# Two-layer transformer with hybrid mixer, stick-breaking attention and gated feed-forward

A Trainium2 kernel in raw Bass, and a series of changes to it. Each change is traced through the code, then its result is given.

The kernel runs sixteen phases of weight products over 256 tokens, each cut into halves of two 128-row weight tiles. The sync queue loads weights into `raw`, ScalarE writes the rounded part `w_hi`, VectorE the remainder `w_lo`, and the PE adds three products per tile into `acc`; `hi_ready`, `lo_ready` and `products_done` guard a ring of four slots. VectorE evacuates finished chunks, and from the first `out` phase on, results needed with features on the partitions are transposed in 32 × 32 blocks into `folded`, stored to DRAM and reloaded by the Pool queue into one of two halves of `spread`. In the `qkv` phase four iterations of four heads form logits and attention weights in numbered slots laid between the halves. Semaphore counts alone order the engines.

## The inputs

The reference program's inputs, by name, type and shape:

~~~text
x: float32 [1, 256, 2048]
mixer_norm_w: float32 [2, 2048]
ffn_norm_w: float32 [2, 2048]
w_ffn_gate: float32 [2, 2048, 5632]
w_ffn_up: float32 [2, 2048, 5632]
w_ffn_down: float32 [2, 5632, 2048]
hyb_w_in: float32 [1, 2048, 3584]
hyb_q_norm_w: float32 [1, 64]
hyb_k_norm_w: float32 [1, 64]
hyb_sinks: float32 [1, 16]
hyb_gate_norm_w: float32 [1, 8, 128]
hyb_w_spatial: float32 [1, 8, 128, 128]
hyb_b_spatial: float32 [1, 8, 128]
hyb_w_out: float32 [1, 2048, 2048]
sb_w_qkv: float32 [1, 2048, 6144]
sb_w_out: float32 [1, 2048, 2048]
~~~

## The kernel

This version passes the check below. Parts that the changes do not touch are left out, as marked.

~~~python
from contextlib import ExitStack
import numpy as np
import concourse.bass as bass
import concourse.mybir as mybir
from concourse.alu_op_type import AluOpType as ALU
F32 = mybir.dt.float32
F32R = mybir.dt.float32r
ACTF = mybir.ActivationFunctionType
AX = mybir.AxisListType
P = 128
SEQ = 256
D = 2048
TT = SEQ // P
KT = D // P
CH = 512
FFN = 5632
FK = FFN // P
EPS = 1e-6
A_DIM, A_HEADS, A_KV = 64, 16, 4
A_PER = A_HEADS // A_KV
A_W, A_KVW = A_HEADS * A_DIM, A_KV * A_DIM
CHUNK = 64
B_GROUPS, B_DIM = 8, 128
B_W = B_GROUPS * B_DIM
C_DIM, C_HEADS = 128, 16
GRP = CH // P
BLK = 32
QUARTERS = P // BLK
PARTS = [4, 4, 3]
FEED_FORWARD = [ph for n, part in enumerate(PARTS) for ph in (("up", part, 2, KT, n), ("down", 1, D // CH, 4 * part, n))]
PHASES = [
    ("in", 1, 7, KT, 0), ("out", 1, D // CH, KT, 0), *FEED_FORWARD,
    ("qkv", 4, 3, KT, 0), ("out", 1, D // CH, KT, 0), *FEED_FORWARD,
]
LAYER1 = len(PHASES) // 2
RING = 4
UNIT = 4
XT_PIECES = [0, 2, 4, 6, 8, 12, KT]
PIECE_AT = {0: 0, 1: 1, 2: 2, 3: 3, 4: 4, 6: 5}
WARM_UP = 14
AHEAD = 2
FOLD_LAG = 6
Z_LAG = 6
class Half:
    def __init__(self, index, s, c, k0, last_k):
        self.index, self.s, self.c, self.k0 = index, s, c, k0
        self.unit, self.part = index // 2, index % 2
        self.slot, self.raw_slot = index % RING, index // 2 % RING
        self.opens, self.closes = k0 == 0, k0 + 2 == last_k
class Iteration:
    def __init__(self, ph, i, base, chunk0):
        self.ph, self.i, self.base = ph, i, base
        units = [(c, k) for c in range(ph.chunks) for k in range(0, ph.tiles, UNIT)]
        self.paired = ph.name in ("out", "down") or ph.name in ("up", "qkv") and i == 0 and ph.part == 0
        if self.paired:
            late = ph.tiles - UNIT
            units = ([(c, k) for c in range(2) for k in range(0, late, UNIT)] + [(0, late), (1, late)] + units[2 * ph.tiles // UNIT:])
        self.halves = [Half(base + 2 * u + q, 2 * u + q, c, k + 2 * q, ph.tiles) for u, (c, k) in enumerate(units) for q in range(2)]
        self.slots = len(self.halves)
        self.ends = [max(h.s for h in self.halves if h.c == c) + 1 for c in range(ph.chunks)]
        self.chunk0 = chunk0
    def last_half(self, c):
        return self.base + self.ends[c] - 1
    def pair(self, c):
        return (self.chunk0 + c) % 2
    def fold_at(self, c):
        return self.ends[c] + (2 if self.paired and c == 1 and self.ph.name != "up" else 0)
    def z_at(self):
        return self.fold_at(1) + Z_LAG
class Phase:
    def __init__(self, n, sums, taken):
        self.n = n
        self.name, self.count, self.chunks, self.tiles, self.part = PHASES[n]
        self.layer = 0 if n < LAYER1 else 1
        self.hidden0 = sum(PARTS[:self.part])
        self.adds = self.name in ("out", "down")
        self.renews = self.name == "out" or self.name == "down" and self.part == len(PARTS) - 1 and n < len(PHASES) - 1
        self.before, self.rows0, self.up0, self.read0, self.turn0, self.fold0 = sums
        self.turns = {"in": 23, "qkv": 2}.get(self.name, 0)
        self.folds = {"up": 1, "qkv": 2}[self.name] * self.count if self.name in ("up", "qkv") else self.chunks if self.renews else 0
        self.iterations = []
        for i in range(self.count):
            self.iterations.append(Iteration(self, i, taken[0], taken[1]))
            taken[0] += self.iterations[-1].slots
            taken[1] += self.chunks
    def chunk(self, i, c):
        return self.read0 + i * self.chunks + c
    def turn(self, i, k=0):
        return self.turn0 + i * self.turns + k
    def fold(self, i):
        return self.fold0 + i
def make_phases():
    out, sums, taken = [], [0] * 6, [0, 0]
    for n in range(len(PHASES)):
        ph = Phase(n, tuple(sums), taken)
        out.append(ph)
        for k, more in enumerate((ph.adds, ph.renews, ph.count if ph.name == "up" else 0, 0 if ph.adds else ph.count * ph.chunks,
                                  ph.count * ph.turns, ph.folds)):
            sums[k] += int(more)
    return out
PH = make_phases()
ITERATIONS = [it for ph in PH for it in ph.iterations]
HALVES = [(it, h) for it in ITERATIONS for h in it.halves]
CHUNKS = [(it, c) for it in ITERATIONS for c in range(it.ph.chunks)]
FOLDS = [(it.ph.name != "qkv", it.i) for it in ITERATIONS if it.ph.folds
         for c in ([1] if it.ph.name == "up" else range(2) if it.ph.name == "qkv" else range(it.ph.chunks))]
def splits(F):
    return sum(split for split, _ in FOLDS[:F])
def running(g):
    return [(it, g - it.base) for it in ITERATIONS if 0 <= g - it.base < it.slots + 16]
BLOCKS = 2 * A_KV
BLOCK0 = 22
IN_END = PH[0].iterations[0].slots
def block_start(n):
    return BLOCK0 + 4 * n
IN_TURNS = sorted(
# ... lines 117 to 120 left out
IN_TURN = {name: k for k, (_, name) in enumerate(IN_TURNS)}
ROOT = {name: n for n, name in enumerate(["x", "k", "q0", "q1", "g0", "g1", "ffn0", "mix1", "ffn1"])}
SLOPES = [float(np.float32(2.0 ** (-8.0 * (h + 1) / A_HEADS))) for h in range(A_HEADS)]
def roots_per(name):
    return {"x": TT, "k": TT * A_KV, "q0": TT * 8, "q1": TT * 8, "g0": TT * GRP, "g1": TT * GRP}.get(name, TT)
LOG_EXP_SET = 6
RENEWALS = [(1, "ffn0"), (2, "mix1"), (3, "ffn1")]
RESIDUALS = sum(ph.name in ("out", "down") for ph in PH)
def residual_of(ph):
    return (ph.before, *(RENEWALS[ph.rows0] if ph.renews else (None, None)))
def diagonal(ap):
    return ap.rearrange("p (b k) -> p b k", b=3)[:, 0:3:2, :]
def build(nc, x, xT, normw, w_gate, w_up, w_down, w_in, qkw, sinks, gnw, ws, bs, w_out0, w_qkv, w_out1,
          ident, dist, tri, strict, out):
    es = ExitStack()
    with es:
        def sem(name):
            return es.enter_context(nc.semaphore(name))
        def sb(name, shape, dt=F32, ctx=None):
            return (ctx or es).enter_context(nc.sbuf_tensor(name, shape, dt))
# ... lines 141 to 174 left out
        with ExitStack() as c0:
# ... lines 176 to 183 left out
            with ExitStack() as c1:
                xT_raw = sb("xT_raw", [P, KT, SEQ], F32, c1)
            att = sb("att", [P, 2, A_PER * SEQ], F32, c0)
            gs = sb("gs", [P, TT, CH], F32, c0)
            us = sb("us", [P, TT, CH], F32, c0)
            pT = sb("pT", [P, 2, CH], F32, c0)
        with ExitStack() as c2:
            hid = sb("hid", [P, TT, CH], F32, c2)
        with ExitStack() as c3:
            qk1 = sb("qk1", [P, 2, TT, CH], F32, c3)
            v1 = sb("v1", [P, TT, CH], F32, c3)
            kT1 = sb("kT1", [P, GRP, SEQ], F32, c3)
            zs = sb("zs", [P, 2, 2, 3 * P], F32, c3)
            soft = sb("soft", [P, 2, 2, 3 * P], F32, c3)
            soft_hi = sb("soft_hi", [P, 2, 2, 3 * P], F32R, c3)
            soft_lo = sb("soft_lo", [P, 2, 2, 3 * P], F32R, c3)
            work = sb("work", [P, 2, 2, 3 * P], F32, c3)
        acc = es.enter_context(nc.psum_tensor("acc", [P, 2, TT, CH], F32))
        turn = es.enter_context(nc.psum_tensor("turn", [P, 2 * CH], F32))
        zb = es.enter_context(nc.psum_tensor("zb", [P, 2 * CH], F32))
        xt_squares = [kv[:, :, :].rearrange("p a b -> p (a b)"), k2[:, :, :, :, :].rearrange("p a b c d -> p (a b c d)"),
# ... lines 205 to 230 left out
        logits_done, logits_read = sem("logits_done"), sem("logits_read")
        top_ready, exp_done, p_ready = sem("top_ready"), sem("exp_done"), sem("p_ready")
        g_gelu, g_ready = sem("g_gelu"), sem("g_ready")
        u_gelu, mix_ready = sem("u_gelu"), sem("mix_ready")
        silu_done = sem("silu_done")
        z_done, z_copied, z_abs, z_exp, z_log = (sem(n) for n in ("z_done", "z_copied", "z_abs", "z_exp", "z_log"))
        soft_made, soft_ready, soft_rounded, soft_split = (sem(n) for n in ("soft_made", "soft_ready", "soft_rounded", "soft_split"))
        sum_done, diff_ready = sem("sum_done"), sem("diff_ready")
        masks_rounded = sem("masks_rounded")
        k1_copied = sem("k1_copied")
        w_exp, w_ready = sem("w_exp"), sem("w_ready")
        stored, last_stored = sem("stored"), sem("last_stored")
        SMALL = [(ident_sb[:], ident), (tri_sb[:], tri), (strict_sb[:], strict), (dist_sb[:], dist),
                 (sinks_sb[:], sinks), (bs_sb[:], bs), (qkw_sb[:, 0:2], qkw), (gnw_sb[:], gnw),
                 (wsT[0:CHUNK], ws[0:CHUNK]), (wsT[CHUNK:P, :, CHUNK:P], ws[CHUNK:P, :, CHUNK:P])]
        def f32(ap):
            return ap.bitcast(F32)
        def lhs(ph):
            return (m_hi, m_lo) if ph.name in ("out", "down") else (xT_hi, xT_lo)
        u_col, g_col = A_W + 2 * A_KVW, A_W + 2 * A_KVW + B_W
        IN_COLS = [A_W, 0, CH, g_col, u_col, g_col + CH, u_col + CH]
# ... lines 252 to 261 left out
        def evacuated(it, c, tt):
            ph = it.ph
            if ph.adds:
                return x_added, 2 * (ph.before * (D // CH) + c) + tt + 1
            return acc_read, 2 * ph.chunk(it.i, c) + tt + 1
        blocks = nc.dram_tensor("blocks", (TT, P, CH), F32, kind="Internal").ap()
        def by_tile(ap):
            return ap.rearrange("p k (a t) -> p k a t", t=BLK)
        def spread_tiles(F):
            return spread[:, F % 2, :, :, :].rearrange("p t q (k b) -> p k (t q) b", k=GRP)
        block = es.enter_context(nc.Block())
        @block.sync
        def _(sp):
            def load_x(piece):
                k0, k1 = XT_PIECES[piece:piece + 2]
                sp.dma_start(xT_raw[:, k0:k1, :], xT[:, k0:k1, :]).then_inc(xt_landed[piece], 16)
            def unit(it, h):
                ph, u = it.ph, h.unit
# ... lines 280 to 289 left out
                if u >= RING:
                    sp.wait_ge(lo_ready, 2 * (u - RING) + 2)
                sp.dma_start(raw[:, h.raw_slot, :, :], src).then_inc(raw_landed[h.raw_slot], 16)
            for it, h in HALVES:
# ... lines 294 to 300 left out
        def _(pool):
            nc.gpsimd.memset(ones_sb[:], 1.0).then_inc(cleared, 1)
            pool.wait_ge(cleared, 1)
            nc.gpsimd.memset(wsT[CHUNK:P, :, 0:CHUNK], 0.0).then_inc(cleared, 1)
            pool.wait_ge(hi_ready, 9)
            for dst, src in SMALL:
                pool.dma_start(dst, src).then_inc(small_landed, 16)
            def bounce(F):
                pool.wait_ge(fold_done, F + 1)
                pool.dma_start(blocks.rearrange("t p n -> p t n"), folded[:, :, :]).then_inc(fold_out, 16)
                pool.wait_ge(fold_out, 16 * F + 16)
                if F >= 2:
                    split, g = FOLDS[F - 2]
                    if split:
                        pool.wait_ge(fold_lo, splits(F - 2) + 1)
                    else:
                        pool.wait_ge(z_done, 2 * g + 2)
                for b in range(QUARTERS):
                    pool.dma_start(spread[b * BLK:(b + 1) * BLK, F % 2, :, :, :].rearrange("j t a r -> j (t a) r"),
                                   blocks[:, :, b * P:(b + 1) * P].rearrange("t (a j) r -> j (t a) r", a=QUARTERS)).then_inc(fold_landed, 16)
                pool.wait_ge(fold_landed, 16 * QUARTERS * (F + 1))
            for F in range(len(FOLDS)):
                bounce(F)
            base = 2 * (D // CH) * (RESIDUALS - 1)
            for c in range(D // CH - 1):
                pool.wait_ge(x_added, base + 2 * c + 2)
                pool.dma_start(out.rearrange("(t p) d -> p t d", p=P)[:, :, c * CH:(c + 1) * CH],
                               x_sb[:, :, c * CH:(c + 1) * CH]).then_inc(stored, 16)
            pool.wait_ge(stored, 16 * (D // CH - 1))
        @block.scalar
        def _(act):
            loaded = [None]
            def log_and_exp():
                if loaded[0] != LOG_EXP_SET:
                    act.add_instruction(mybir.InstLoadActFuncSet(name=nc.get_next_instruction_name(), ins=[], outs=[],
                                                                 engine=mybir.EngineType.Activation, act_func_set_id=LOG_EXP_SET))
                loaded[0] = LOG_EXP_SET
            def other_table():
                loaded[0] = None
            act.dma_start(normw_sb[:], normw).then_inc(nw_landed, 16)
            log_and_exp()
            def half(it, h):
                if h.index in PIECE_AT:
                    piece = PIECE_AT[h.index]
                    act.wait_ge(xt_landed[piece], 16)
                    if piece == 0:
                        act.wait_ge(nw_landed, 16)
                    for k in range(*XT_PIECES[piece:piece + 2]):
                        ins = nc.scalar.activation(xT_hi[:, k, :], xT_raw[:, k, :], ACTF.Copy, scale=normw_sb[:, 0, k:k + 1])
                    ins.then_inc(xt_hi, 1)
                if h.index in (0, 2):
                    act.wait_ge(first_landed[h.unit], 16)
                elif h.part == 0 or h.index in (1, 3):
                    act.wait_ge(raw_landed[h.raw_slot], 16 * (h.unit // RING + 1))
                if h.index >= RING:
                    act.wait_ge(products_done, 2 * (h.index - RING) + 2)
                nc.scalar.activation(w_hi[:, h.slot, :, :], raw[:, h.raw_slot, 2 * h.part:2 * h.part + 2, :], ACTF.Copy).then_inc(hi_ready, 1)
            def take_hi(K, dst, src, scale=None):
                act.wait_ge(turned, K + 1)
                for n, (d, s) in enumerate(zip(dst, src)):
                    if scale is None:
                        ins = nc.scalar.activation(d, s, ACTF.Copy)
                    else:
                        ins = nc.scalar.activation(d, s, ACTF.Copy, scale=scale[n])
                ins.then_inc(act_took, 1)
            def fold_take_hi(F, dst, src, scale=None):
                act.wait_ge(fold_landed, 16 * QUARTERS * (F + 1))
                for n, (d, s) in enumerate(zip(dst, src)):
                    if scale is None:
                        ins = nc.scalar.activation(d, s, ACTF.Copy)
                    else:
                        ins = nc.scalar.activation(d, s, ACTF.Copy, scale=scale[n])
                ins.then_inc(fold_hi, 1)
            def take_root(name):
                r, n = ROOT[name], roots_per(name)
                log_and_exp()
                act.wait_ge(root_var, r + 1)
                nc.scalar.activation(log[:, 0:n], var[:, 0:n], ACTF.Ln).then_inc(root_log, 1)
                act.wait_ge(root_log, r + 1)
                nc.scalar.activation(root[:, 0:n], log[:, 0:n], ACTF.Exp, scale=-0.5).then_inc(root_y, 1)
            def residual(it, t):
                before, row, name = residual_of(it.ph)
                if row is None:
                    return
                for c in range(it.ph.chunks):
                    if t == it.ends[c]:
                        for tt in range(TT):
                            act.wait_ge(x_added, 2 * (before * (D // CH) + c) + tt + 1)
                            nc.scalar.activation(zb[:, tt * CH:(tt + 1) * CH], x_sb[:, tt, c * CH:(c + 1) * CH], ACTF.Square,
                                                 accum_out=squares[:, tt, c:c + 1]).then_inc(squared, 1)
                    if t == it.fold_at(c) + FOLD_LAG:
                        F = it.ph.fold(c)
# ... lines 393 to 397 left out
            def in_work(t):
                ph = PH[0]
                if 3 <= t <= 6:
                    nc.scalar.activation(xt_squares[t - 3], xT_raw[:, 4 * t - 12:4 * t - 8, :].rearrange("p k t -> p (k t)"),
                                         ACTF.Square).then_inc(xt_squared, 1)
                if t == 9:
                    take_root("x")
                if t == 12:
                    act.wait_ge(acc_read, 2)
                    nc.scalar.activation(sq[:, :, 0:A_KVW], kv[:, :, 0:A_KVW], ACTF.Square).then_inc(a_squared, 1)
                    take_root("k")
                if t == 16:
                    nc.scalar.activation(tri_r[:, :], tri_sb[:, :], ACTF.Copy)
                    nc.scalar.activation(ones_r[:, :], ones_sb[:, :], ACTF.Copy).then_inc(masks_rounded, 1)
                if t == 13:
                    for tt in range(TT):
# ... lines 414 to 417 left out
                if t == 15:
                    act.wait_ge(scale_ready, 1)
                    take_hi(ph.turn(0, IN_TURN["k"]), [kT[:, 0:2, :].rearrange("p h t -> p (h t)")], [turn[:, 0:CH]], [qkw_sb[:, 1:2]])
                for b in range(2):
                    if t == 17 + 8 * b:
                        act.wait_ge(acc_read, 2 * (b + 1) + 2)
                        nc.scalar.activation(sq[:, :, :], qs[:, :, :], ACTF.Square).then_inc(a_squared, 1)
                    if t == 18 + 8 * b:
                        take_root(f"q{b}")
# ... lines 427 to 429 left out
                for b in range(2):
                    o = 16 * b
                    if t == 33 + o:
                        act.wait_ge(acc_read, 2 * (3 + 2 * b) + 2)
                        nc.scalar.activation(gs[:, :, :], gs[:, :, :], ACTF.Gelu_apprx_tanh).then_inc(g_gelu, 1)
                        other_table()
                    if t == 34 + o:
                        act.wait_ge(g_gelu, b + 1)
                        nc.scalar.activation(sq[:, :, :], gs[:, :, :], ACTF.Square).then_inc(a_squared, 1)
                    if t == 35 + o:
                        take_root(f"g{b}")
                    if t == 41 + o:
                        act.wait_ge(acc_read, 2 * (4 + 2 * b) + 2)
                        nc.scalar.activation(us[:, :, :], us[:, :, :], ACTF.Gelu_apprx_tanh).then_inc(u_gelu, 1)
                        other_table()
                    if t == (45, 58)[b]:
                        K = ph.turn(0, IN_TURN[f"gate{b}"])
                        act.wait_ge(turned, K + 1)
                        for g in range(GRP):
                            ins = nc.scalar.activation(sq[:, 1, g * P:(g + 1) * P], turn[:, CH + g * P:CH + (g + 1) * P],
# ... lines 450 to 454 left out
                for n in range(BLOCKS):
                    s, g, T = block_start(n), n // 2, n % 2
                    W = P * (T + 1)
                    if t == s + 2:
                        log_and_exp()
                        act.wait_ge(top_ready, n + 1)
                        for j in range(A_PER):
                            a = att[:, n % 2, j * W:(j + 1) * W]
                            nc.scalar.activation(a, a, ACTF.Exp, bias=neg_top[:, j:j + 1], accum_out=sums[:, j:j + 1])
                        nc.scalar.activation(sink_e[:, :], sink_e[:, :], ACTF.Exp).then_inc(exp_done, 1)
                    if t == s + 5:
                        w = CH if T else CH // 2
# ... lines 467 to 472 left out
            def up_work(it, t):
                ph, i = it.ph, it.i
                if t == it.ends[0] + 1:
                    act.wait_ge(acc_read, 2 * ph.chunk(i, 0) + 2)
                    nc.scalar.activation(hid[:, :, :], hid[:, :, :], ACTF.Silu).then_inc(silu_done, 1)
                    other_table()
                if t == it.fold_at(1) + FOLD_LAG:
                    F = ph.fold(i)
                    fold_take_hi(F, [by_tile(m_hi[:, 4 * i:4 * i + 4, :])], [spread_tiles(F)])
            def qkv_work(it, t):
                ph, g = it.ph, it.i
                zt = it.z_at()
                if t == zt - 1:
                    F = ph.fold(2 * g + 1)
                    act.wait_ge(fold_landed, 16 * QUARTERS * (F + 1))
                    nc.scalar.activation(by_tile(kT1[:, :, :]), spread_tiles(F), ACTF.Copy).then_inc(k1_copied, 1)
                zv = zb[:, :].rearrange("p (h c) -> p h c", h=2)[:, :, 0:3 * P]
                for p in range(2):
                    n = 2 * g + p
                    if t == zt + p:
                        act.wait_ge(z_done, n + 1)
                        nc.scalar.activation(zs[:, p], zv, ACTF.Copy).then_inc(z_copied, 1)
                    if t == zt + 1 + 2 * p:
                        act.wait_ge(z_copied, n + 1)
                        nc.scalar.activation(work[:, p], zs[:, p], ACTF.Abs).then_inc(z_abs, 1)
                    if t == zt + 2 + p:
                        act.wait_ge(z_abs, n + 1)
                        nc.scalar.activation(work[:, p], work[:, p], ACTF.Exp, scale=-1.0).then_inc(z_exp, 1)
                    if t == zt + 2 + 3 * p:
                        act.wait_ge(z_exp, n + 1)
                        nc.scalar.activation(work[:, p], work[:, p], ACTF.Ln, bias=1.0).then_inc(z_log, 1)
                    if t == zt + 4 + 3 * p:
                        act.wait_ge(soft_ready, n + 1)
                        nc.scalar.activation(soft_hi[:, p], soft[:, p], ACTF.Copy).then_inc(soft_rounded, 1)
                    if t == zt + 6 + 3 * p:
                        act.wait_ge(diff_ready, n + 1)
                        nc.scalar.activation(work[:, p], work[:, p], ACTF.Exp).then_inc(w_exp, 1)
                    if t == zt + 8 + 3 * p:
                        take_hi(ph.turn(g, p), [m_hi[:, slice(4 * g + 2 * p, 4 * g + 2 * p + 2), :]],
                                [turn[:, 0:CH].rearrange("p (h t) -> p h t", h=2)])
            def between(it, t):
                if it.ph.name == "in":
                    in_work(t)
                elif it.ph.name == "up":
                    up_work(it, t)
                elif it.ph.name == "qkv":
                    qkv_work(it, t)
                else:
                    residual(it, t)
            for it, h in HALVES:
                half(it, h)
                if h.index == 16:
                    act.dma_start(x_sb[:], x.rearrange("(t p) d -> p t d", p=P)).then_inc(x_landed, 16)
                for work_of in running(h.index - AHEAD):
                    between(*work_of)
        @block.vector
        def _(dve):
            links = [0]
            def link(ins):
                links[0] += 1
                ins.then_inc(dve_chain, 1)
                dve.wait_ge(dve_chain, links[0])
            def half(it, h):
                if h.index in PIECE_AT:
# ... lines 537 to 541 left out
                    ins.then_inc(xt_lo, 1)
                dve.wait_ge(hi_ready, h.index + 1)
                nc.vector.tensor_tensor(w_lo[:, h.slot, :, :], raw[:, h.raw_slot, 2 * h.part:2 * h.part + 2, :],
                                        f32(w_hi[:, h.slot, :, :]), ALU.subtract).then_inc(lo_ready, 1)
            def evacuate(it, c, dst, const=None):
                for tt in range(TT):
                    dve.wait_ge(products_done, 2 * it.last_half(c) + tt + 1)
                    if const is None:
                        ins = nc.vector.tensor_scalar(dst[:, tt, :], acc[:, it.pair(c), tt, :], rstd[:, tt:tt + 1], None, ALU.mult)
                    else:
                        ins = nc.vector.tensor_scalar(dst[:, tt, :], acc[:, it.pair(c), tt, :], rstd[:, tt:tt + 1], const,
                                                      ALU.mult, ALU.mult)
                    ins.then_inc(acc_read, 1)
            def give_var(name, sums_in, width):
                n = roots_per(name)
                if sums_in is not None:
                    shape = sums_in.shape
                    dst = var[:, 0:n]
                    if len(shape) == 4:
                        dst = dst.rearrange("p (t h) -> p t h", t=shape[1])
                    link(nc.vector.tensor_reduce(dst, sums_in, AX.X, ALU.add))
                nc.vector.tensor_scalar(var[:, 0:n], var[:, 0:n], 1.0 / width, EPS, ALU.mult, ALU.add).then_inc(root_var, 1)
            def refine(name, dst=None):
                n = roots_per(name)
                y, v, w = root[:, 0:n], var[:, 0:n], step[:, 0:n]
                dve.wait_ge(root_y, ROOT[name] + 1)
                link(nc.vector.tensor_tensor(w, v, y, ALU.mult))
                link(nc.vector.tensor_tensor(w, w, y, ALU.mult))
                link(nc.vector.tensor_scalar(w, w, -0.5, 1.5, ALU.mult, ALU.add))
                link(nc.vector.tensor_tensor(y if dst is None else dst, y, w, ALU.mult))
            def take_lo(K, dst, src, hi, scale=None):
                dve.wait_ge(act_took, K + 1)
                for n, (d, s, h) in enumerate(zip(dst, src, hi)):
                    if scale is None:
                        ins = nc.vector.tensor_tensor(d, s, f32(h), ALU.subtract)
                    else:
                        ins = nc.vector.scalar_tensor_tensor(out=d, in0=s, scalar=scale[n], in1=f32(h), op0=ALU.mult, op1=ALU.subtract)
                ins.then_inc(dve_took, 1)
            def fold(F, src):
                dve.wait_ge(fold_out, 16 * F)
                for tt in range(TT):
                    ins = nc.vector.transpose(folded[:, tt, :].rearrange("p (b k t) -> p b k t", b=QUARTERS, k=GRP),
                                              src[:, tt, :].rearrange("p (k b j) -> p b k j", k=GRP, b=QUARTERS))
                ins.then_inc(fold_done, 1)
            def fold_take_lo(F, dst, src, hi, scale=None):
                dve.wait_ge(fold_hi, splits(F) + 1)
                for n, (d, s, h) in enumerate(zip(dst, src, hi)):
                    if scale is None:
                        ins = nc.vector.tensor_tensor(d, s, f32(h), ALU.subtract)
                    else:
                        ins = nc.vector.scalar_tensor_tensor(out=d, in0=s, scalar=scale[n], in1=f32(h), op0=ALU.mult, op1=ALU.subtract)
                ins.then_inc(fold_lo, 1)
            def take(K, dst, src, scale=None):
                dve.wait_ge(turned, K + 1)
                if scale is None:
                    nc.vector.tensor_copy(dst, src).then_inc(dve_took, 1)
                else:
                    nc.vector.tensor_scalar(dst, src, scale, None, ALU.mult).then_inc(dve_took, 1)
            def leave(it, c):
                ph, i = it.ph, it.i
                if ph.name == "in":
                    if c == 1:
                        dve.wait_ge(v_ready, 1)
                    evacuate(it, c, [kv, qs, qs, gs, us, gs, us][c])
                elif ph.name == "qkv":
                    if c == 0:
                        evacuate(it, c, qk1[:, 0], C_DIM ** -0.5)
                    else:
                        evacuate(it, c, (qk1[:, 1], v1)[c - 1])
                elif ph.name == "up":
                    if c == 0:
                        evacuate(it, c, hid)
                        return
                    dve.wait_ge(silu_done, ph.up0 + i + 1)
                    for tt in range(TT):
                        dve.wait_ge(products_done, 2 * it.last_half(1) + tt + 1)
                        nc.vector.scalar_tensor_tensor(out=hid[:, tt, :], in0=acc[:, it.pair(1), tt, :], scalar=rstd[:, tt:tt + 1],
                                                       in1=hid[:, tt, :], op0=ALU.mult, op1=ALU.mult).then_inc(acc_read, 1)
                else:
# ... lines 621 to 625 left out
                    for tt in range(TT):
                        dve.wait_ge(products_done, 2 * it.last_half(c) + tt + 1)
                        xs = x_sb[:, tt, c * CH:(c + 1) * CH]
                        nc.vector.tensor_tensor(xs, acc[:, it.pair(c), tt, :], xs, ALU.add).then_inc(x_added, 1)
            def residual(it, t):
                before, row, name = residual_of(it.ph)
                if row is None:
                    return
                for c in range(it.ph.chunks):
# ... lines 635 to 637 left out
                    if t == it.fold_at(c) + FOLD_LAG:
                        F = it.ph.fold(c)
# ... lines 640 to 648 left out
            def in_work(t):
# ... lines 650 to 724 left out
                for n in range(BLOCKS):
                    s, g, T = block_start(n), n // 2, n % 2
                    W = P * (T + 1)
# ... lines 728 to 758 left out
            def up_work(it, t):
                ph, i = it.ph, it.i
                if t == it.fold_at(1):
                    dve.wait_ge(acc_read, 2 * ph.chunk(i, 1) + 2)
                    fold(ph.fold(i), hid)
                if t == it.fold_at(1) + FOLD_LAG:
                    F, hi = ph.fold(i), by_tile(m_hi[:, 4 * i:4 * i + 4, :])
                    fold_take_lo(F, [by_tile(m_lo[:, 4 * i:4 * i + 4, :])], [spread_tiles(F)], [hi])
            def qkv_work(it, t):
                ph, g = it.ph, it.i
                for c in range(2):
                    if t == it.fold_at(c):
                        dve.wait_ge(acc_read, 2 * ph.chunk(g, c) + 2)
                        fold(ph.fold(2 * g + c), qk1[:, c])
                zt = it.z_at()
                zv = zb[:, :].rearrange("p (h c) -> p h c", h=2)[:, :, 0:3 * P]
                for p in range(2):
                    n = 2 * g + p
                    if t == zt + 3 + 3 * p:
                        dve.wait_ge(z_log, n + 1)
                        nc.vector.scalar_tensor_tensor(out=soft[:, p], in0=zs[:, p], scalar=0.0, in1=work[:, p],
                                                       op0=ALU.max, op1=ALU.add).then_inc(soft_made, 1)
                        dve.wait_ge(soft_made, n + 1)
                        for h in range(2):
                            d = diagonal(soft[:, p, h])
                            ins = nc.vector.tensor_tensor(d, d, strict_sb[:, :].unsqueeze(1).to_broadcast([P, 2, P]), ALU.mult)
                        ins.then_inc(soft_ready, 1)
                    if t == zt + 4 + 3 * p:
                        dve.wait_ge(soft_rounded, n + 1)
                        nc.vector.tensor_tensor(soft_lo[:, p], soft[:, p], f32(soft_hi[:, p]), ALU.subtract).then_inc(soft_split, 1)
                    if t == zt + 5 + 3 * p:
                        dve.wait_ge(sum_done, n + 1)
                        nc.vector.tensor_tensor(work[:, p], zs[:, p], zv, ALU.subtract).then_inc(diff_ready, 1)
                    if t == zt + 7 + 3 * p:
                        dve.wait_ge(w_exp, n + 1)
                        for h in range(2):
                            d = diagonal(work[:, p, h])
                            ins = nc.vector.scalar_tensor_tensor(out=d, in0=d, scalar=1.0,
                                                                 in1=strict_sb[:, :].unsqueeze(1).to_broadcast([P, 2, P]),
                                                                 op0=ALU.min, op1=ALU.mult)
                        ins.then_inc(w_ready, 1)
                    if t == zt + 8 + 3 * p:
                        at = (slice(None), slice(4 * g + 2 * p, 4 * g + 2 * p + 2), slice(None))
                        take_lo(ph.turn(g, p), [m_lo[at]], [turn[:, 0:CH].rearrange("p (h t) -> p h t", h=2)], [m_hi[at]])
# ... lines 803 to 811 left out
            def leaves(g):
                for it, t in running(g):
                    for c, end in enumerate(it.ends):
                        if t == (11 if (it.ph.n, c) == (0, 0) else end):
                            leave(it, c)
# ... lines 817 to 824 left out
        def _(pe):
            def stationary_ready(it, h):
                n = it.ph.n
                if n == 0:
                    if h.s in PIECE_AT:
                        pe.wait_ge(xt_lo, PIECE_AT[h.s] + 1)
                    return
                prev = PH[n - 1]
                if n == 1:
                    name = f"o{h.k0 + 1}" if h.k0 < 8 else f"mix{(h.k0 - 8) // 4}"
                    pe.wait_ge(dve_took, prev.turn(0, IN_TURN[name]) + 1)
                elif prev.name == "qkv":
                    pe.wait_ge(dve_took, prev.turn(h.k0 // 4, h.k0 // 2 % 2) + 1)
                elif prev.folds:
                    pe.wait_ge(fold_lo, splits(prev.fold(h.k0 // 4)) + 1)
            def half(it, h):
                ph = it.ph
                hi, lo = lhs(ph)
                if it.i == 0 and h.c == 0:
                    stationary_ready(it, h)
                pe.wait_ge(lo_ready, h.index + 1)
                for tt in range(TT):
                    if h.opens and it.chunk0 + h.c >= 2:
                        pe.wait_ge(*evacuated(*CHUNKS[it.chunk0 + h.c - 2], tt))
                    dst = acc[:, it.pair(h.c), tt, :]
                    for k in range(2):
                        at = slice(tt * P, (tt + 1) * P)
                        xh, xl = hi[:, h.k0 + k, at], lo[:, h.k0 + k, at]
                        wh, wl = w_hi[:, h.slot, k, :], w_lo[:, h.slot, k, :]
                        nc.tensor.matmul(dst, xh, wh, start=h.opens and k == 0, stop=False)
                        nc.tensor.matmul(dst, xh, wl, start=False, stop=False)
                        ins = nc.tensor.matmul(dst, xl, wh, start=False, stop=h.closes and k == 1)
                    ins.then_inc(products_done, 1)
            def turn_free(K):
                if K == 0:
                    return
                pe.wait_ge(act_took, K)
                pe.wait_ge(dve_took, K)
            def turn_tiles(K, tiles):
                turn_free(K)
                for at, src in tiles:
                    ins = nc.tensor.transpose(turn[:, at:at + P], src, ident_sb[:, :])
                ins.then_inc(turned, 1)
            def turn_chunk(K, src):
                turn_tiles(K, [(k * SEQ + tt * P, src[:, tt, k * P:(k + 1) * P]) for k in range(4) for tt in range(TT)])
            def in_work(t):
# ... lines 871 to 900 left out
                for n in range(BLOCKS):
                    s, g, T = block_start(n), n // 2, n % 2
                    W = P * (T + 1)
                    if t == s:
                        K = ph.turn(0, IN_TURN["q0" if g < 2 else "q1"]) + 1
# ... lines 906 to 922 left out
                    if t == s + 6:
                        pe.wait_ge(v_ready, 1)
                        turn_free(ph.turn(0, IN_TURN[f"o{n}"]))
                        for k in range(T + 1):
                            ins = nc.tensor.matmul(turn[:, 0:CH], v2[:, k, g].rearrange("p o d -> p (o d)"), pT[:, k, :],
                                                   start=k == 0, stop=k == T)
                        ins.then_inc(turned, 1)
            def qkv_work(it, t):
                ph, g = it.ph, it.i
                zt = it.z_at()
                for p in range(2):
                    n = 2 * g + p
                    if t == zt + p:
                        pe.wait_ge(k1_copied, g + 1)
                        if p:
                            pe.wait_ge(z_copied, n)
                        elif g:
                            pe.wait_ge(diff_ready, n)
                        for h in range(2):
                            kh = kT1[:, 2 * p + h, :]
                            qh = spread[:, ph.fold(2 * g) % 2, :, :, (2 * p + h) * BLK:(2 * p + h + 1) * BLK]
                            nc.tensor.matmul(zb[:, h * CH:h * CH + SEQ].rearrange("p (t a b) -> p t a b", t=TT, a=QUARTERS),
                                             kh[:, 0:P], qh, start=True, stop=True)
                            ins = nc.tensor.matmul(zb[:, h * CH + SEQ:h * CH + SEQ + P].rearrange("p (a b) -> p a b", a=QUARTERS),
                                                   kh[:, P:], qh[:, 1], start=True, stop=True)
                        ins.then_inc(z_done, 1)
                    if t == zt + 5 + 3 * p:
                        if g == 0:
                            pe.wait_ge(masks_rounded, 1)
                        pe.wait_ge(soft_split, n + 1)
                        if p:
                            pe.wait_ge(diff_ready, n)
                        else:
                            pe.wait_ge(z_copied, n + 2)
                        for h in range(2):
                            z = zb[:, h * CH:h * CH + 3 * P]
                            nc.tensor.matmul(z, tri_r[:, :], soft_hi[:, p, h, :], start=True, stop=False)
                            nc.tensor.matmul(z, tri_r[:, :], soft_lo[:, p, h, :], start=False, stop=False)
                            nc.tensor.matmul(z[:, P:2 * P], ones_r[:, :], soft_hi[:, p, h, 2 * P:], start=False, stop=False)
                            ins = nc.tensor.matmul(z[:, P:2 * P], ones_r[:, :], soft_lo[:, p, h, 2 * P:], start=False, stop=True)
                        ins.then_inc(sum_done, 1)
                    if t == zt + 8 + 3 * p:
                        pe.wait_ge(w_ready, n + 1)
                        pe.wait_ge(acc_read, 2 * ph.chunk(g, 2) + 2)
                        turn_free(ph.turn(g, p))
                        for h in range(2):
                            col = (2 * p + h) * C_DIM
                            o = turn[:, h * SEQ:(h + 1) * SEQ]
                            nc.tensor.matmul(o, v1[:, 0, col:col + C_DIM], work[:, p, h, 0:2 * P], start=True, stop=False)
                            ins = nc.tensor.matmul(o[:, P:], v1[:, 1, col:col + C_DIM], work[:, p, h, 2 * P:], start=False, stop=True)
                        ins.then_inc(turned, 1)
            def between(it, t):
                if it.ph.name == "in":
                    in_work(t)
                elif it.ph.name == "qkv":
                    qkv_work(it, t)
# ... lines 979 to 999 left out
def kernel(x, mixer_norm_w, ffn_norm_w, w_ffn_gate, w_ffn_up, w_ffn_down, hyb_w_in, hyb_q_norm_w, hyb_k_norm_w,
# ... lines 1001 to 1003 left out
    def lay(a):
        return np.ascontiguousarray(np.asarray(a))
    def feature_major(w):
        return np.asarray(w).reshape(KT, P).T
# ... lines 1008 to 1024 left out
    aps = {n: nc.dram_tensor(f"in_{n}", a.shape, mybir.dt.from_np(a.dtype), kind="ExternalInput").ap() for n, a in arrays.items()}
    out = nc.dram_tensor("out_0", (SEQ, D), F32, kind="ExternalOutput").ap()
# ... lines 1027 to 1030 left out
~~~

## The check

Each version is built for the chip and then run in the instruction-level simulator with its race detector on. The run must end, and the outputs must be finite and agree with the reference within bounds. A version can fail by a data race (a PSUM bank conflict among them), a semaphore race, a deadlock, NaN or inf, wrong values, a read of memory that it has not written, or a refusal by the build. The simulator fills memory that was never written with NaN and refuses most reads of bytes that still belong to an earlier tile.

## Change 1, to the kernel above

~~~diff
--- before.py
+++ after.py
@@ -190,8 +190,9 @@
         with ExitStack() as c2:
             hid = sb("hid", [P, TT, CH], F32, c2)
         with ExitStack() as c3:
-            qk1 = sb("qk1", [P, 2, TT, CH], F32, c3)
+            qk1 = sb("qk1", [P, TT, CH], F32, c3)
             v1 = sb("v1", [P, TT, CH], F32, c3)
+            qT1 = sb("qT1", [P, GRP, SEQ], F32, c3)
             kT1 = sb("kT1", [P, GRP, SEQ], F32, c3)
             zs = sb("zs", [P, 2, 2, 3 * P], F32, c3)
             soft = sb("soft", [P, 2, 2, 3 * P], F32, c3)
@@ -237,7 +238,7 @@
         soft_made, soft_ready, soft_rounded, soft_split = (sem(n) for n in ("soft_made", "soft_ready", "soft_rounded", "soft_split"))
         sum_done, diff_ready = sem("sum_done"), sem("diff_ready")
         masks_rounded = sem("masks_rounded")
-        k1_copied = sem("k1_copied")
+        qk_copied = sem("qk_copied")
         w_exp, w_ready = sem("w_exp"), sem("w_ready")
         stored, last_stored = sem("stored"), sem("last_stored")
         SMALL = [(ident_sb[:], ident), (tri_sb[:], tri), (strict_sb[:], strict), (dist_sb[:], dist),
@@ -314,7 +315,7 @@
                     if split:
                         pool.wait_ge(fold_lo, splits(F - 2) + 1)
                     else:
-                        pool.wait_ge(z_done, 2 * g + 2)
+                        pool.wait_ge(qk_copied, g)
                 for b in range(QUARTERS):
                     pool.dma_start(spread[b * BLK:(b + 1) * BLK, F % 2, :, :, :].rearrange("j t a r -> j (t a) r"),
                                    blocks[:, :, b * P:(b + 1) * P].rearrange("t (a j) r -> j (t a) r", a=QUARTERS)).then_inc(fold_landed, 16)
@@ -482,10 +483,11 @@
             def qkv_work(it, t):
                 ph, g = it.ph, it.i
                 zt = it.z_at()
-                if t == zt - 1:
-                    F = ph.fold(2 * g + 1)
-                    act.wait_ge(fold_landed, 16 * QUARTERS * (F + 1))
-                    nc.scalar.activation(by_tile(kT1[:, :, :]), spread_tiles(F), ACTF.Copy).then_inc(k1_copied, 1)
+                for c in range(2):
+                    if t == it.fold_at(c) + FOLD_LAG + 2 * (1 - c):
+                        F = ph.fold(2 * g + c)
+                        act.wait_ge(fold_landed, 16 * QUARTERS * (F + 1))
+                        nc.scalar.activation(by_tile((qT1, kT1)[c][:, :, :]), spread_tiles(F), ACTF.Copy).then_inc(qk_copied, 1)
                 zv = zb[:, :].rearrange("p (h c) -> p h c", h=2)[:, :, 0:3 * P]
                 for p in range(2):
                     n = 2 * g + p
@@ -605,9 +607,11 @@
                     evacuate(it, c, [kv, qs, qs, gs, us, gs, us][c])
                 elif ph.name == "qkv":
                     if c == 0:
-                        evacuate(it, c, qk1[:, 0], C_DIM ** -0.5)
+                        evacuate(it, c, qk1, C_DIM ** -0.5)
                     else:
-                        evacuate(it, c, (qk1[:, 1], v1)[c - 1])
+                        if c == 1:
+                            dve.wait_ge(fold_done, ph.fold(2 * i) + 1)
+                        evacuate(it, c, (qk1, v1)[c - 1])
                 elif ph.name == "up":
                     if c == 0:
                         evacuate(it, c, hid)
@@ -769,7 +773,7 @@
                 for c in range(2):
                     if t == it.fold_at(c):
                         dve.wait_ge(acc_read, 2 * ph.chunk(g, c) + 2)
-                        fold(ph.fold(2 * g + c), qk1[:, c])
+                        fold(ph.fold(2 * g + c), qk1)
                 zt = it.z_at()
                 zv = zb[:, :].rearrange("p (h c) -> p h c", h=2)[:, :, 0:3 * P]
                 for p in range(2):
@@ -933,18 +937,15 @@
                 for p in range(2):
                     n = 2 * g + p
                     if t == zt + p:
-                        pe.wait_ge(k1_copied, g + 1)
+                        pe.wait_ge(qk_copied, 2 * g + 2)
                         if p:
                             pe.wait_ge(z_copied, n)
                         elif g:
                             pe.wait_ge(diff_ready, n)
                         for h in range(2):
-                            kh = kT1[:, 2 * p + h, :]
-                            qh = spread[:, ph.fold(2 * g) % 2, :, :, (2 * p + h) * BLK:(2 * p + h + 1) * BLK]
-                            nc.tensor.matmul(zb[:, h * CH:h * CH + SEQ].rearrange("p (t a b) -> p t a b", t=TT, a=QUARTERS),
-                                             kh[:, 0:P], qh, start=True, stop=True)
-                            ins = nc.tensor.matmul(zb[:, h * CH + SEQ:h * CH + SEQ + P].rearrange("p (a b) -> p a b", a=QUARTERS),
-                                                   kh[:, P:], qh[:, 1], start=True, stop=True)
+                            kh, qh = kT1[:, 2 * p + h, :], qT1[:, 2 * p + h, :]
+                            nc.tensor.matmul(zb[:, h * CH:h * CH + SEQ], kh[:, 0:P], qh[:, :], start=True, stop=True)
+                            ins = nc.tensor.matmul(zb[:, h * CH + SEQ:h * CH + SEQ + P], kh[:, P:], qh[:, P:], start=True, stop=True)
                         ins.then_inc(z_done, 1)
                     if t == zt + 5 + 3 * p:
                         if g == 0:
~~~

The change halves `qk1`, copies both query and key folds out of `spread` into `qT1` and `kT1` under `qk_copied`, and waits for `fold_done` before reusing `qk1`. Two things are to be checked: whether `bounce` overwrites a half of `spread` only after the copy of fold F - 2 has read it, and whether both folds' data are in `qT1` and `kT1` before the `z_done` matmuls.

`FOLDS` still stores `it.i`, so `pool.wait_ge(qk_copied, g)` awaits 0 for folds 21 and 22 and orders nothing there. `bounce` also awaits `fold_done` at F + 1. With `base` the first half of iteration g, the next query fold follows the evacuation of its chunk, hence `products_done`, `lo_ready` and `hi_ready` of half `base` + 31. ScalarE issues that half after its wait on `z_done` at half `base` + 26 (+ 24 for g > 0), and the PE posts `z_done` only past `pe.wait_ge(qk_copied, 2 * g + 2)`. For g = 3 the next fold is that of `out`, whose first chunk ends at half 461, past the wait at half 448. Both copies have ended before either half of `spread` is rewritten.

Each copy awaits `fold_landed` at 64 × (F + 1), and `bounce` awaits that total before the next fold, so no later DMA fills the count. The copies stand at slots 22 and 24, or 16 and 22, the key copy printed above the `z_done` wait of its slot. With one increment each, 2g + 2 means both.

Verdict: it passes the check.

Result: the version passed the check.

## Change 2, on top of change 1

~~~diff
--- before.py
+++ after.py
@@ -40,7 +40,7 @@
 WARM_UP = 14
 AHEAD = 2
 FOLD_LAG = 6
-Z_LAG = 6
+Z_LAG = 8
 class Half:
     def __init__(self, index, s, c, k0, last_k):
         self.index, self.s, self.c, self.k0 = index, s, c, k0
@@ -846,18 +846,20 @@
                 hi, lo = lhs(ph)
                 if it.i == 0 and h.c == 0:
                     stationary_ready(it, h)
-                pe.wait_ge(lo_ready, h.index + 1)
+                pe.wait_ge(hi_ready, h.index + 1)
                 for tt in range(TT):
                     if h.opens and it.chunk0 + h.c >= 2:
                         pe.wait_ge(*evacuated(*CHUNKS[it.chunk0 + h.c - 2], tt))
-                    dst = acc[:, it.pair(h.c), tt, :]
+                    dst, at = acc[:, it.pair(h.c), tt, :], slice(tt * P, (tt + 1) * P)
                     for k in range(2):
-                        at = slice(tt * P, (tt + 1) * P)
-                        xh, xl = hi[:, h.k0 + k, at], lo[:, h.k0 + k, at]
-                        wh, wl = w_hi[:, h.slot, k, :], w_lo[:, h.slot, k, :]
-                        nc.tensor.matmul(dst, xh, wh, start=h.opens and k == 0, stop=False)
-                        nc.tensor.matmul(dst, xh, wl, start=False, stop=False)
-                        ins = nc.tensor.matmul(dst, xl, wh, start=False, stop=h.closes and k == 1)
+                        wh = w_hi[:, h.slot, k, :]
+                        nc.tensor.matmul(dst, hi[:, h.k0 + k, at], wh, start=h.opens and k == 0, stop=False)
+                        nc.tensor.matmul(dst, lo[:, h.k0 + k, at], wh, start=False, stop=False)
+                pe.wait_ge(lo_ready, h.index + 1)
+                for tt in range(TT):
+                    dst, at = acc[:, it.pair(h.c), tt, :], slice(tt * P, (tt + 1) * P)
+                    for k in range(2):
+                        ins = nc.tensor.matmul(dst, hi[:, h.k0 + k, at], w_lo[:, h.slot, k, :], start=False, stop=h.closes and k == 1)
                     ins.then_inc(products_done, 1)
             def turn_free(K):
                 if K == 0:
~~~

The change raises `Z_LAG` to 8 and splits the PE's `half` into `w_hi` products after `hi_ready` and `w_lo` products after `lo_ready`. Two things are to be checked: whether every operand of the first pass is complete when only `hi_ready` has been awaited, and whether the last `qkv` turns are issued on the PE before `stationary_ready` waits for their `dve_took` counts.

The first pass reads `w_hi`, `hi` and `lo`. The activation into the slot of `w_hi` increments `hi_ready` once per half, so `h.index + 1` covers it. `stationary_ready` runs before and awaits `xt_lo`, `dve_took` or `fold_lo`, the counts put on the `lo` remainders; `take_lo` and `fold_take_lo` start only after `act_took` and `fold_hi`, so the `hi` parts are complete too. `evacuated` frees each bank, the two `tt` groups lie in separate banks of `acc`, and `w_lo` is read only below `pe.wait_ge(lo_ready, h.index + 1)`.

Iteration 3 of `qkv` begins at half 424 with `z_at` = 16 + 8 = 24, so its turns, at `zt + 8 + 3 * p`, fall in slots 456 and 459. `out` begins at 448, and its paired order puts chunk 0's `k0` 12 and 14 at halves 460 and 461, where `dve_took` 30 and 31 are awaited. ScalarE takes the last turn at loop index 461, whose own half needs only the products of half 457. With the PE's slots numbered by its own halves, each turn precedes its wait, and slots up to 37 stay below the limit of 40.

Verdict: it passes the check.

Result: the version passed the check.

## Change 3, to the kernel above

~~~diff
--- before.py
+++ after.py
@@ -842,7 +842,7 @@
                 hi, lo = lhs(ph)
                 if it.i == 0 and h.c == 0:
                     stationary_ready(it, h)
-                pe.wait_ge(lo_ready, h.index + 1)
+                pe.wait_ge(hi_ready, h.index + 1)
                 for tt in range(TT):
                     if h.opens and it.chunk0 + h.c >= 2:
                         pe.wait_ge(*evacuated(*CHUNKS[it.chunk0 + h.c - 2], tt))
~~~

The change makes the PE's `half` wait for `hi_ready` in place of `lo_ready` before its matmuls, whose order stays as it was. Two things are to be checked: whether the DVE's subtraction into the slot of `w_lo` is complete before the matmul that reads it, and whether `xT_lo` and `m_lo` are ordered before their matmuls by the waits in `stationary_ready`.

For each tile `half` issues three matmuls, and the second, `nc.tensor.matmul(dst, xh, wl, start=False, stop=False)`, reads `w_lo[:, h.slot, k, :]`. VectorE fills that slot with its `ALU.subtract`, which stands below `dve.wait_ge(hi_ready, h.index + 1)` and increments `lo_ready` when it ends. The PE now awaits the same `hi_ready` count. One increment by ScalarE therefore releases the writer and the reader together, and no wait in the PE's `half` names `lo_ready` any more. At half 0, `hi_ready` = 1 starts a subtraction over 1024 elements per partition, while the PE is only one matmul away from reading the result.

For the stationary operands, `stationary_ready` still awaits `xt_lo`, `dve_took` or `fold_lo`, so `xT_lo` and `m_lo` are ordered. At half 0 it awaits `xt_lo` at 1, but VectorE posts that above its wait on `hi_ready`, hence ahead of the subtraction, and the count says nothing about `w_lo`. The first read of `w_lo` races with the write.

Verdict: it fails with a data race.

Result: the version failed with a data race.

~~~text
RaceCondition: Single-core race (core 0)
READ(w_lo) without proper synchronization with prior op WRITE(w_lo) which is DVE instruction #3, but this READ is only synchronized with DVE instructions through #2.
Prior Instruction I-3590 : DVE TensorTensor wait:S[hi_ready]>=1 out=[dt.float32r@w_lo_set:[[4096, 128], [1, 1024]]] in=[dt.float32@raw_set:[[8192, 128], [1, 1024]], dt.float32@w_hi_set:[[4096, 128], [1, 1024]]] op=AluOpType.subtract  update:S[lo_ready]++1
Current Instruction I-6320 :  PE Matmult out=[dt.float32@acc_set:[[2048, 128], [1, 512]]] in=[dt.float32r@w_lo_set:[[4096, 128], [1, 512]], dt.float32r@xT_hi_set:[[4096, 128], [1, 128]]] start_tensor_calc=False stop_tensor_calc=False tile_size=(128, 128) tile_position=(0, 0) 
~~~

## Change 4, on top of change 2

~~~diff
--- before.py
+++ after.py
@@ -40,7 +40,7 @@
 WARM_UP = 14
 AHEAD = 2
 FOLD_LAG = 6
-Z_LAG = 8
+Z_LAG = 7
 class Half:
     def __init__(self, index, s, c, k0, last_k):
         self.index, self.s, self.c, self.k0 = index, s, c, k0
@@ -102,7 +102,7 @@
 ITERATIONS = [it for ph in PH for it in ph.iterations]
 HALVES = [(it, h) for it in ITERATIONS for h in it.halves]
 CHUNKS = [(it, c) for it in ITERATIONS for c in range(it.ph.chunks)]
-FOLDS = [(it.ph.name != "qkv", it.i) for it in ITERATIONS if it.ph.folds
+FOLDS = [(it.ph.name != "qkv", 2 * it.i + c + 1) for it in ITERATIONS if it.ph.folds
          for c in ([1] if it.ph.name == "up" else range(2) if it.ph.name == "qkv" else range(it.ph.chunks))]
 def splits(F):
     return sum(split for split, _ in FOLDS[:F])
~~~

The change lowers `Z_LAG` to 7 and makes the number in `FOLDS`, which `bounce` awaits on `qk_copied`, count each fold's copy. Two things are to be checked: whether `qk_copied` can reach the awaited count without needing the fold that `bounce` holds back, and whether both copies are issued on the scalar engine before its wait on `z_done` at the new `z_at`.

The `qkv` phase owns folds 19 to 26, with 19 + 2g for queries and 20 + 2g for keys. `FOLDS` now holds 2g + 1 and 2g + 2 for them, the values of `qk_copied` after exactly those copies. For fold F, `bounce` awaits the copy of fold F - 2. That copy needs `fold_landed` at 64 × (F - 1), which `bounce(F - 2)` brought about earlier on the same queue. ScalarE issues it at half `base` + 24 or + 26 in iteration 0 and + 18 or + 24 later, where `half` asks for products four halves back; fold F is evacuated only past half `base` + 31. The largest count awaited, 8 for fold 28, equals four iterations of two copies.

The copies stand at `fold_at(c) + FOLD_LAG + 2 * (1 - c)`, slots 22 and 24 in iteration 0, 16 and 22 afterwards. `z_at` is 18 + 7 = 25 and 16 + 7 = 23. Both copies are issued ahead of ScalarE's wait on `z_done`, so the PE's `pe.wait_ge(qk_copied, 2 * g + 2)` is met.

Verdict: it passes the check.

Result: the version passed the check.

## Change 5, on top of change 2

~~~diff
--- before.py
+++ after.py
@@ -40,7 +40,7 @@
 WARM_UP = 14
 AHEAD = 2
 FOLD_LAG = 6
-Z_LAG = 8
+Z_LAG = 7
 class Half:
     def __init__(self, index, s, c, k0, last_k):
         self.index, self.s, self.c, self.k0 = index, s, c, k0
@@ -102,7 +102,7 @@
 ITERATIONS = [it for ph in PH for it in ph.iterations]
 HALVES = [(it, h) for it in ITERATIONS for h in it.halves]
 CHUNKS = [(it, c) for it in ITERATIONS for c in range(it.ph.chunks)]
-FOLDS = [(it.ph.name != "qkv", it.i) for it in ITERATIONS if it.ph.folds
+FOLDS = [(it.ph.name != "qkv", 2 * it.i + c + 1) for it in ITERATIONS if it.ph.folds
          for c in ([1] if it.ph.name == "up" else range(2) if it.ph.name == "qkv" else range(it.ph.chunks))]
 def splits(F):
     return sum(split for split, _ in FOLDS[:F])
@@ -609,8 +609,6 @@
                     if c == 0:
                         evacuate(it, c, qk1, C_DIM ** -0.5)
                     else:
-                        if c == 1:
-                            dve.wait_ge(fold_done, ph.fold(2 * i) + 1)
                         evacuate(it, c, (qk1, v1)[c - 1])
                 elif ph.name == "up":
                     if c == 0:
~~~

The change lowers `Z_LAG` to 7, makes `FOLDS` count each `qkv` copy, and drops the `fold_done` wait before the second evacuation into `qk1`. Two things are to be checked: whether the transpose's reads of `qk1` in `fold` are ordered before the next evacuation writes it, and whether the count that `bounce` awaits on `qk_copied` is reached by copies that do not depend on that `bounce`.

In iteration 0 of `qkv`, `fold_at(0)` is slot 14. There `fold` issues two transposes that read `qk1[:, 0, :]` and `qk1[:, 1, :]`; only the second increments `fold_done`. At slot 16 `leave` calls `evacuate(it, c, (qk1, v1)[c - 1])`, which for chunk 1 writes `qk1[:, 0, :]`, the same bytes. Its one wait is `products_done` at 2 × 367 + 1 = 735, a count of matmuls, not of transposes. It carries `lo_ready` of half 367 too, but VectorE, if it works `AHEAD` of the slots like ScalarE, issues that subtraction before the transposes. In the printed lines `fold_done` is now awaited by Pool alone, and what Pool passes on comes back as `fold_out` for the next fold at slot 18 and `fold_landed` for the copy at slot 22, both after the write. VectorE's queue order does not settle it: the Trainium skill's VectorE page calls the drain between instructions a start-to-start gap, not a fence. The keys overwrite `qk1` unordered against the query transposes.

The second place holds. `FOLDS` gives 2g + 1 and 2g + 2, the counts after the copies of fold F - 2, and those need only `fold_landed` from `bounce(F - 2)`. The race on `qk1` decides.

Verdict: it fails with a data race.

Result: the version failed with a data race.

~~~text
RaceCondition: Single-core race (core 0)
WRITE(qk1) without proper synchronization with prior op READ(qk1) which is DVE instruction #759, but this WRITE is only synchronized with DVE instructions through #757.
Prior Instruction I-5062 : DVE StreamTranspose wait:S[fold_out]>=304 out=[dt.float32@folded_set:[[1024, 128], [1, 512]]] in=[dt.float32@qk1_set:[[1024, 128], [32, 4], [128, 4], [1, 32]]] 
Current Instruction I-5067 : DVE TensorScalarPtr wait:S[products_done]>=735 out=[dt.float32@qk1_set:[[1024, 128], [1, 512]]] in=[dt.float32@acc_set:[[2048, 128], [1, 512]], dt.float32@rstd_set:[[2, 128], [1, 1]]] op0=AluOpType.mult reverse0=False op1=AluOpType.bypass reverse1=False apply_transpose=False is_tensor_scalar_addr=False is_scalar_tensor_tensor=False is_tensor_tensor_scan=False negate_second_output=False  update:S[acc_read]++1
~~~

## Change 6, to the kernel above

~~~diff
--- before.py
+++ after.py
@@ -846,14 +846,16 @@
                 for tt in range(TT):
                     if h.opens and it.chunk0 + h.c >= 2:
                         pe.wait_ge(*evacuated(*CHUNKS[it.chunk0 + h.c - 2], tt))
-                    dst = acc[:, it.pair(h.c), tt, :]
+                    dst, at = acc[:, it.pair(h.c), tt, :], slice(tt * P, (tt + 1) * P)
                     for k in range(2):
-                        at = slice(tt * P, (tt + 1) * P)
-                        xh, xl = hi[:, h.k0 + k, at], lo[:, h.k0 + k, at]
-                        wh, wl = w_hi[:, h.slot, k, :], w_lo[:, h.slot, k, :]
-                        nc.tensor.matmul(dst, xh, wh, start=h.opens and k == 0, stop=False)
-                        nc.tensor.matmul(dst, xh, wl, start=False, stop=False)
-                        ins = nc.tensor.matmul(dst, xl, wh, start=False, stop=h.closes and k == 1)
+                        wh = w_hi[:, h.slot, k, :]
+                        nc.tensor.matmul(dst, hi[:, h.k0 + k, at], wh, start=h.opens and k == 0, stop=False)
+                        nc.tensor.matmul(dst, lo[:, h.k0 + k, at], wh, start=False, stop=False)
+                pe.wait_ge(lo_ready, h.index + 1)
+                for tt in range(TT):
+                    dst, at = acc[:, it.pair(h.c), tt, :], slice(tt * P, (tt + 1) * P)
+                    for k in range(2):
+                        ins = nc.tensor.matmul(dst, hi[:, h.k0 + k, at], w_lo[:, h.slot, k, :], start=False, stop=h.closes and k == 1)
                     ins.then_inc(products_done, 1)
             def turn_free(K):
                 if K == 0:
~~~

The change reorders the PE's `half` so that all products with `w_hi` come first and those with `w_lo` follow a second wait on `lo_ready`. Two things are to be checked: whether the sums for both `tt` stay intact in `acc` while their accumulation groups are open together, and whether each `products_done` increment follows every read and write that its waiters rely on.

`acc` gives each `(pair, tt)` 512 fp32 columns, 2048 bytes. `acc`, `turn` and `zb` take 8 + 4 + 4 KiB and fill the 16 KiB of a partition, so each such block is one whole bank. The Trainium skill's PSUM page says a first matmul clears the written bits of its own bank alone. `start=h.opens and k == 0` falls on the first matmul into each bank, after that `tt`'s `evacuated` wait. The four first-pass and two second-pass products then add up, and neither group disturbs the other.

`products_done` is attached to the last second-pass matmul of each `tt`. Matmuls complete in program order by the skill's TensorE page, so 2 × index + tt + 1 covers all six products that `evacuate` reads. Before refilling a slot of `w_hi`, ScalarE awaits `2 * (h.index - RING) + 2`, the `tt` = 1 increment, which follows every read of the slot in both passes. VectorE refills `w_lo` only after the `hi_ready` of that new activation.

Verdict: it passes the check.

Result: the version passed the check.

## Change 7, on top of change 2

~~~diff
--- before.py
+++ after.py
@@ -40,7 +40,7 @@
 WARM_UP = 14
 AHEAD = 2
 FOLD_LAG = 6
-Z_LAG = 8
+Z_LAG = 7
 class Half:
     def __init__(self, index, s, c, k0, last_k):
         self.index, self.s, self.c, self.k0 = index, s, c, k0
@@ -102,7 +102,7 @@
 ITERATIONS = [it for ph in PH for it in ph.iterations]
 HALVES = [(it, h) for it in ITERATIONS for h in it.halves]
 CHUNKS = [(it, c) for it in ITERATIONS for c in range(it.ph.chunks)]
-FOLDS = [(it.ph.name != "qkv", it.i) for it in ITERATIONS if it.ph.folds
+FOLDS = [(it.ph.name != "qkv", 2 * it.i + c + 1) for it in ITERATIONS if it.ph.folds
          for c in ([1] if it.ph.name == "up" else range(2) if it.ph.name == "qkv" else range(it.ph.chunks))]
 def splits(F):
     return sum(split for split, _ in FOLDS[:F])
@@ -846,7 +846,7 @@
                 hi, lo = lhs(ph)
                 if it.i == 0 and h.c == 0:
                     stationary_ready(it, h)
-                pe.wait_ge(hi_ready, h.index + 1)
+                pe.wait_ge(lo_ready, h.index + 1)
                 for tt in range(TT):
                     if h.opens and it.chunk0 + h.c >= 2:
                         pe.wait_ge(*evacuated(*CHUNKS[it.chunk0 + h.c - 2], tt))
~~~

The change lowers `Z_LAG` to 7, makes `FOLDS` count each `qkv` copy, and has the PE's `half` await `lo_ready` before both passes. Two things are to be checked: whether each `qk_copied` count awaited in `bounce` can be reached without that `bounce` finishing, and whether `lo_ready` for a half can be reached without that half's own `products_done`.

For folds 21 to 28, `bounce` now awaits `qk_copied` at 1 to 8, that is F - 20, the count after the copy of fold F - 2. That copy awaits `fold_landed` at 64 × (F - 1), and Pool finished `bounce(F - 2)` before it came to F. On ScalarE the copies stand at slots 22 and 24 of iteration 0, 16 and 22 of the others, ahead of the `z_done` waits that begin at `z_at` 25 and 23. Nothing in front of a copy needs the `bounce` that awaits it.

`lo_ready` of half i comes from VectorE's subtraction, which awaits `hi_ready` at i + 1. ScalarE's activation for half i awaits the load of its unit and `products_done` at 2 × (i - 4) + 2, so half i - 4. The sync queue refills a `raw` slot after `lo_ready` at `2 * (u - RING) + 2`, again older halves, and an evacuation at slot `end` awaits half `end` - 1. Each of these links points backwards, to products the PE issued before this wait; the repeated wait below asks for the same count.

Verdict: it passes the check.

Result: the version passed the check.

## Change 8, on top of change 6

~~~diff
--- before.py
+++ after.py
@@ -102,7 +102,7 @@
 ITERATIONS = [it for ph in PH for it in ph.iterations]
 HALVES = [(it, h) for it in ITERATIONS for h in it.halves]
 CHUNKS = [(it, c) for it in ITERATIONS for c in range(it.ph.chunks)]
-FOLDS = [(it.ph.name != "qkv", it.i) for it in ITERATIONS if it.ph.folds
+FOLDS = [(it.ph.name != "qkv", 2 * it.i + c + 1) for it in ITERATIONS if it.ph.folds
          for c in ([1] if it.ph.name == "up" else range(2) if it.ph.name == "qkv" else range(it.ph.chunks))]
 def splits(F):
     return sum(split for split, _ in FOLDS[:F])
~~~

The change replaces the iteration number stored in `FOLDS` with a per-fold count, `2 * it.i + c + 1`, leaving its uses untouched. Two things are to be checked: whether `z_done` can reach the `2 * g + 2` that `bounce` awaits before later folds are needed, and whether that count covers the last read of the half of `spread` being overwritten.

Folds 19 and 20 are the query and key folds of `qkv` iteration 0, 21 and 22 those of iteration 1. Fold 19 now carries 2 × 0 + 0 + 1 = 1, and the unchanged `pool.wait_ge(z_done, 2 * g + 2)` turns it into 4 for fold 21. `z_done` rises by one per `p`, so iteration 0 brings it to 2, and 3 and 4 belong to iteration 1. There the PE first waits at `pe.wait_ge(k1_copied, g + 1)`, for 2. ScalarE posts that after `fold_landed` reaches 64 × 23 = 1472, the landing of fold 22. `bounce(22)` follows `bounce(21)` in Pool's loop, and `bounce(21)` is parked on `z_done` at 4. The circle is closed.

As for cover, the half that fold 21 overwrites is last read by iteration 0's query matmuls, the increments up to 2, and the key copy precedes those through `k1_copied`. A count of 4 lies beyond every such read, so no byte is overwritten early. The wait asks for too much, and Pool, ScalarE and PE stop on one another.

Verdict: it deadlocks.

Result: the version deadlocked.

~~~text
DeadlockException: Deadlock detected!
simulate(): machine quiescent with 18 timeline(s) still parked — deadlock:
  core 0 I-1012: parked on SemWait { wait: SyncWait { sync_type: semaphore, id: 154, ant_name: Some("z_done"), wait_mode: sem_ge_imm, wait_value: Some(4), wait_reg: None }, receive_overhead_ns: 8 }
  core 0 I-12338: parked on SemWait { wait: SyncWait { sync_type: semaphore, id: 166, ant_name: Some("k1_copied"), wait_mode: sem_ge_imm, wait_value: Some(2), wait_reg: None }, receive_overhead_ns: 12 }
  core 0 I-2551: parked on SemWait { wait: SyncWait { sync_type: semaphore, id: 131, ant_name: Some("fold_landed"), wait_mode: sem_ge_imm, wait_value: Some(1472), wait_reg: None }, receive_overhead_ns: 8 }
[cut]
~~~
